# A change to a kernel

A Trainium2 kernel in Tile for eight cores. Each change is traced through the code before it is run; then its result is given, and at the end why.

## The inputs

From the reference program:

~~~python
D_MODEL = 1024
BATCH = 1
SEQ = 512
DEPTH = 1
HEAD_DIM = 64
POOL_WINDOWS = (2, 4, 8, 16)
POOL_WIDTH = D_MODEL // 4
POOL_GROUP = POOL_WIDTH // len(POOL_WINDOWS)
RWKV_WIDTH = 3 * D_MODEL // 8
RWKV_HEADS = RWKV_WIDTH // HEAD_DIM
DECAY_LORA = 64
ICLR_LORA = 64
GATE_LORA = 128
VRES_LORA = 32
RWKV_GN_EPS = 64e-5
RWKV_COLS = 3 * RWKV_WIDTH + DECAY_LORA + ICLR_LORA + GATE_LORA
MLSTM_WIDTH = D_MODEL - POOL_WIDTH - RWKV_WIDTH
MLSTM_HEADS = MLSTM_WIDTH // HEAD_DIM
MLSTM_CONV = 4
MLSTM_CHUNK = 64
MLSTM_COLS = 4 * MLSTM_WIDTH + 2 * MLSTM_HEADS
D_MIX = POOL_WIDTH + RWKV_WIDTH + MLSTM_WIDTH
D_IN = POOL_WIDTH + RWKV_COLS + MLSTM_COLS
N_EXPERTS = 32
TOP_K = 4
D_FF = D_MODEL
SWIGLU_LIMIT = 7.0
SWIGLU_ALPHA = 1.702
MOE_BLOCK = 256
LN_EPS = 1e-5
DEEPNORM_ALPHA = (2 * DEPTH) ** 0.25
DEEPNORM_BETA = (8 * DEPTH) ** -0.25
kernel_name = 'hybrid_pool_rwkv7_mlstm_moe_deepnorm'
F32 = jnp.float32
~~~

The reference program's inputs, by name, type and shape, before any split over the cores:

~~~text
x: bfloat16 [1, 512, 1024]
w_in: bfloat16 [1, 1024, 3212]
pool_w: bfloat16 [1, 4, 64, 64]
pool_scale: bfloat16 [1, 256]
rwkv_mu: bfloat16 [1, 1408]
rwkv_w0: bfloat16 [1, 384]
rwkv_w2: bfloat16 [1, 64, 384]
rwkv_a0: bfloat16 [1, 384]
rwkv_a2: bfloat16 [1, 64, 384]
rwkv_g2: bfloat16 [1, 128, 384]
rwkv_kk_scale: bfloat16 [1, 384]
rwkv_ka: bfloat16 [1, 384]
rwkv_rk: bfloat16 [1, 6, 64]
rwkv_lnx_g: bfloat16 [1, 384]
rwkv_lnx_b: bfloat16 [1, 384]
rwkv_v0: bfloat16 [0, 384]
rwkv_v1: bfloat16 [0, 1024, 32]
rwkv_v2: bfloat16 [0, 32, 384]
mlstm_conv_w: bfloat16 [1, 4, 768]
mlstm_conv_b: bfloat16 [1, 768]
mlstm_b_i: bfloat16 [1, 6]
mlstm_b_f: bfloat16 [1, 6]
mlstm_norm_g: bfloat16 [1, 384]
w_out: bfloat16 [1, 1024, 1024]
ln1_g: bfloat16 [1, 1024]
ln1_b: bfloat16 [1, 1024]
router_w: bfloat16 [1, 1024, 32]
router_b: bfloat16 [1, 32]
w_gate_up: bfloat16 [1, 32, 1024, 2048]
b_gate_up: bfloat16 [1, 32, 2048]
w_down: bfloat16 [1, 32, 1024, 1024]
b_down: bfloat16 [1, 32, 1024]
ln2_g: bfloat16 [1, 1024]
ln2_b: bfloat16 [1, 1024]
~~~

## The kernel

This version passes the check below. Parts that the changes do not touch are left out, as marked.

~~~python
import ml_dtypes
import numpy as np
import concourse.bass as bass
import concourse.tile as tile
from concourse import mybir
A = mybir.AluOpType
AF = mybir.ActivationFunctionType
F32 = mybir.dt.float32
BF = mybir.dt.bfloat16
ALPHA = 2.0 ** 0.25
CAP = 128
GROUPS = [list(range(8))]
def input_shard_spec():
    ax = ("core_a", "core_b", "hbm")
    return {
# ... lines 16 to 22 stand in the diff
    q, r = p // 64, p % 64
    same = (q[:, None] == q[None, :])
    le = (p[:, None] <= p[None, :])
    lt = (p[:, None] < p[None, :])
    cols = {}
    cols["ident"] = np.eye(128)
    cols["i2"] = (r[:, None] == np.arange(64)[None, :])
    cols["mus"] = same & lt
    cols["mui"] = same & le
    cols["mls"] = same & lt.T
    cols["obd"] = same
    cols["tri"] = lt
    cols["ones"] = np.ones((128, 128))
    cols["iota"] = np.tile(np.arange(CAP)[None, :], (128, 1))
    cols["caus"] = le
# ... lines 38 to 40 left out
    f["identf"] = np.eye(128)
    f["triinc"] = le
    f["onesf"] = np.ones((128, 128))
# ... lines 44 to 60 left out
def kernel(tc, ins, outs, dbg=None):
    nc = tc.nc
    mm = nc.tensor.matmul
    act = nc.scalar.activation
    dve, pool_e, sc = nc.vector, nc.gpsimd, nc.scalar
# ... lines 66 to 75 left out
    def openp(name, space="sb", bufs=1, **kw):
        g = (tc.sbuf_pool if space == "sb" else tc.psum_pool)(name=name, bufs=bufs, **kw)
        ctxs.append(g)
        return g, g.__enter__()
    _perg, per = openp("per")
# ... lines 81 to 83 left out
    def ps(name, dt=F32):
        return psp.tile([128, 512 if dt == F32 else 1024], dt, name=name, tag="ps")
    def bcast(ap, shape):
        return ap.to_broadcast(shape)
    cb = per.tile([128, ba.shape[1]], BF, name="cb")
    cf = per.tile([128, fa.shape[1]], F32, name="cf")
    def C(k):
        o, n = bo[k]
        return cb[:, o:o + n]
    def CF(k):
        o, n = fo[k]
        return cf[:, o:o + n]
    yall = per.tile([128, 8, 64], BF, name="yall")
    allh = per.tile([128, 4, 2, 512], BF, name="allh")
    gm = per.tile([128, 4, 4], F32, name="gm")
    hf = per.tile([128, 512], F32, name="hf")
    hb = per.tile([128, 512], BF, name="hb")
    lnp = per.tile([128, 4, 512], BF, name="lnp")
    rw = per.tile([128, 8, 32], F32, name="rw")
    rb = per.tile([128, 32], BF, name="rb")
# ... lines 104 to 110 stand in the diff
    Wp = prj[:, 9872:11920].rearrange("p (k t) -> p k t", k=8)
    x_sb = prj[:, 11920:16016].rearrange("p (k t) -> p k t", k=4)
    Wg = prj[:, 16016:16112].rearrange("p (k t) -> p k t", k=8)
    wo = wp.tile([128, 8, 1024], BF, name="wdn", tag="wdn", bufs=1)
    mixg, mx = openp("mix")
    tpg, tp = openp("tmp", bufs=2)
    pw = mx.tile([64, 138], BF, name="pw")
    cw = mx.tile([128, 5], BF, name="cw")
    mugd = mx.tile([128, 1], BF, name="mugd")
    bif = mx.tile([128, 2], BF, name="bif")
    rows = mx.tile([128, 3, 64], BF, name="rows")
    w2bd = mx.tile([128, 2, 128], BF, name="w2bd")
    g2 = mx.tile([128, 64], BF, name="g2")
    pwt = mx.tile([128, 2, 64], BF, name="pwt")
    psc = mx.tile([128, 2], BF, name="psc")
# ... lines 126 to 148 left out
    def hsl(name):
        return ins[name][0, bass.ds(h * 64, 64)].unsqueeze(1)
    with nc.allow_non_contiguous_dma(reason="small params"):
# ... lines 152 to 161 left out
        lg_(out=mugd[:], in_=ins["rwkv_mu"][0, 1280:1408].unsqueeze(1))
        for j, n in enumerate(("mlstm_b_i", "mlstm_b_f")):
            lg_(out=bif[:, j:j + 1], in_=ins[n][0, bass.ds(h, 1)].partition_broadcast(128))
        for j in range(2):
            lg_(out=cw[64 * j:64 * j + 64, 0:4], in_=ins["mlstm_conv_w"][0, :, bass.ds(h * 64 + 384 * j, 64)].rearrange("t c -> c t"))
            lg_(out=cw[64 * j:64 * j + 64, 4:5], in_=ins["mlstm_conv_b"][0, bass.ds(h * 64 + 384 * j, 64)].unsqueeze(1))
    def late_loads():
# ... lines 169 to 175 left out
        for j, n in enumerate(("rwkv_lnx_g", "rwkv_lnx_b", "mlstm_norm_g")):
            ld(out=rows[:, j, :], in_=ins[n][0, bass.ds(h * 64, 64)].partition_broadcast(128))
    def later_loads():
        ld(out=rwb[:], in_=ins["router_w"][0, :, :].rearrange("(k p) e -> p k e", p=128))
        for dh in range(2):
            ld(out=xr[64 * dh:64 * dh + 64, :], in_=ins["x"][0, bass.ds(pid * 64, 64), 512 * dh:512 * dh + 512])
        for j, n in enumerate(("ln1_g", "ln1_b", "ln2_g", "ln2_b")):
            for dh in range(2):
                ld(out=lnp[64 * dh:64 * dh + 64, j, :], in_=ins[n][0, 512 * dh:512 * dh + 512].partition_broadcast(64))
        ld(out=rb[:], in_=ins["router_b"][0, :].partition_broadcast(128))
        ld(out=bgu_r[:], in_=ins["b_gate_up"][0, :, :].rearrange("e (b f) -> (e b) f", f=128))
        ld(out=bdn[:], in_=ins["b_down"][0, :, :])
    wgu, wdn, wld = [None] * 4, [None] * 4, []
    def wdma(out, in_):
# ... lines 190 to 192 left out
        wld.append(i)
# ... lines 194 to 213 left out
    man = tc.manual_schedule(engines={mybir.EngineType.Activation})
    f2 = lambda a: a.rearrange("p a b -> p (a b)")
    ident = C("ident")
    ALL = slice(0, 128)
    Hs = [slice(0, 64), slice(64, 128)]
    def t32(name, tag=None, dt=F32):
        return mx.tile([128, 4, 64], dt, name=name, tag=tag or name)
# ... lines 221 to 228 left out
    eps = mx.tile([128, 4], F32, name="eps")
    for j, v in enumerate((64e-5, 1e-5, 1.0, float(15 * np.log(2.0)))):
        dve.memset(eps[:, j:j + 1], v)
    mh = per.tile([128, 4], F32, name="mh")
    dve.memset(mh[:], -0.5)
    Va = mx.tile([128, 4, 65], BF, name="Va")
    dve.memset(Va[:, :, 64:65], 1.0)
    man.__enter__()
    nc.scalar.preload_act_table_set("exp_and_others")
    n_ev = 0
    for b in range(4):
        for kh in range(2):
            pt = ps("xt", BF)
            for k4 in range(4):
                k = kh * 4 + k4
                nc.tensor.transpose(pt[:, k4 * 128:(k4 + 1) * 128], x_sb[:, b, k * 128:(k + 1) * 128], ident)
            dst = xT[:, kh * 4:kh * 4 + 4, 16 + 128 * b:144 + 128 * b]
            src = pt[:, 0:512].rearrange("p (k t) -> p k t", k=4)
            if n_ev % 2:
                sc.copy(dst, src)
# ... lines 249 to 252 left out
    mm(pp[:, 0:138], lhsT=C("dup")[0:64, :], rhs=pw[:], start=True, stop=True)
    par = mx.tile([128, 10], F32, name="par")
    dve.tensor_copy(par[:], pp[:, 0:10])
    for g in range(2):
        sc.copy(w2bd[Hs[g], :, Hs[g]], pp[Hs[g], 10:138].rearrange("p (j n) -> p j n", j=2))
    par2 = mx.tile([128, 10], F32, name="par2")
    dve.tensor_scalar(par2[:], par[:], -1.0, 1.0, op0=A.mult, op1=A.add)
# ... lines 260 to 262 left out
    dve.tensor_scalar(kab[:], par[:, 8:9], -0.5, 1.0, op0=A.mult, op1=A.add)
# ... lines 264 to 267 left out
        pt = ps(name)
# ... lines 269 to 273 left out
    def mix(v, i, out_list):
        t = tp.tile([128, 4, 64], F32, name="mixt", tag="mixt")
        act(t[:], v[:, :, 0:64], AF.Copy, scale=par[:, i:i + 1])
        for (o, s) in out_list:
            dve.scalar_tensor_tensor(o, v[s, :, 1:65], par2[s, i:i + 1], t[s], op0=A.mult, op1=A.add)
# ... lines 279 to 285 left out
    act(thb[:], wdm[:], AF.Tanh)
    kp = proj_par(64, "k")
    zp = ps("zp")
    mm(zp[:, 256:512], lhsT=w2bd[:, 1, :], rhs=f2(adm[:]), start=True, stop=True, skip_group_check=True)
    mm(zp[:, 0:256], lhsT=w2bd[:, 0, :], rhs=f2(thb[:]), start=True, stop=True, skip_group_check=True)
    tw, ta = t32("tw"), t32("ta")
    act(f2(tw[:]), zp[:, 0:256], AF.Tanh, scale=0.5, bias=hpar[:, 5:6])
    act(f2(ta[:]), zp[:, 256:512], AF.Tanh, scale=0.5, bias=hpar[:, 6:7])
    km = t32("km")
    mix(kp, 1, [(km[:], ALL)])
    lw = t32("lw")
    cdec = -0.5 * float(np.exp(-0.5))
    dve.tensor_scalar(lw[:], tw[:], cdec, cdec, op0=A.mult, op1=A.add)
    G = t32("G")
    dve.tensor_tensor_scan(f2(G[:]), C("rst"), f2(lw[:]), 0.0, op0=A.mult, op1=A.add)
    Gm1 = t32("Gm1", "tw")
    pool_e.tensor_tensor(Gm1[:], G[:], lw[:], op=A.subtract)
    sqk = t32("sqk", dt=BF)
    act(sqk[:], km[:], AF.Square, scale=par[:, 7:8])
    rp = proj_par(0, "r")
    vp = proj_par(128, "v")
    sp_ = ps("ssum")
    mm(sp_[:, 0:256], lhsT=C("obd"), rhs=f2(sqk[:]), start=True, stop=True)
    kq = t32("kq")
    pool_e.tensor_scalar(kq[:], ta[:], hpar[:, 8:9], kab[:], op0=A.mult, op1=A.add)
    ssm = t32("ssm", "lw")
    rm = t32("rm")
    eP, eN, ePm = t32("eP"), t32("eN"), t32("ePm")
    mix(rp, 0, [(rm[:], ALL)])
    mix(vp, 2, [(Vbd[s, :, s], s) for s in Hs])
    dve.tensor_scalar(f2(ssm[:]), sp_[:, 0:256], 1e-24, None, op0=A.max)
    cwf = mx.tile([128, 5], F32, name="cwf")
    dve.tensor_copy(cwf[:], cw[:])
    gdp = mx.tile([128, 2], F32, name="gdp")
# ... lines 320 to 378 stand in the diff
    bb = t32("bb")
    dve.scalar_tensor_tensor(bb[:], ta[:], 1.0, kkn[:], op0=A.add, op1=A.mult)
# ... lines 381 to 394 stand in the diff
        st = mx.tile([128, 4, 6], F32, name=name + "st")
        mv = mx.tile([128, 4, 2], F32, name=name + "mv")
        for p in range(4):
            dve.bn_stats(st[:, p, :], y[:, p, :])
# ... lines 399 to 406 stand in the diff
        return o
    def pool_gen():
        xo = mx.tile([128, 8, 80], BF, name="xo")
        pool_e.tensor_copy(xo[:], xT[:, :, bass.ds(pid * 64, 80)])
        yield
        pu = ps("pu")
        for j in range(2):
            for k in range(8):
                mm(pu[:, 80 * j:80 * j + 80], lhsT=Wp[:, k, 128 * j:128 * j + 128], rhs=xo[:, k, :], start=k == 0, stop=k == 7, skip_group_check=True)
        u0 = mx.tile([128, 2, 80], F32, name="u0")
        sc.copy(u0[:].rearrange("p a b -> p (a b)"), pu[:, 0:160])
        s2 = mx.tile([128, 2, 80], F32, name="s2")
        s4 = mx.tile([128, 2, 80], F32, name="s4")
        s8 = mx.tile([128, 80], F32, name="s8")
        s16 = mx.tile([128, 80], F32, name="s16")
        pool_e.tensor_tensor(s2[:, :, 1:80], u0[:, :, 1:80], u0[:, :, 0:79], op=A.add)
        pool_e.tensor_tensor(s4[:, :, 3:80], s2[:, :, 3:80], s2[:, :, 1:78], op=A.add)
        yield
        pool_e.tensor_tensor(s8[:, 7:80], s4[:, 1, 7:80], s4[:, 1, 3:76], op=A.add)
        pool_e.tensor_tensor(s16[:, 15:80], s8[:, 15:80], s8[:, 7:72], op=A.add)
        dp = mx.tile([128, 2, 64], F32, name="dp")
        for j, g, srcw in ((0, 0, s2[0:64, 0, 16:80]), (0, 1, s4[64:128, 0, 16:80]), (1, 0, s8[0:64, 16:80]), (1, 1, s16[64:128, 16:80])):
            pool_e.tensor_tensor(dp[Hs[g], j, :], srcw, rct[Hs[g], j, :], op=A.mult)
        yield
        dpb = mx.tile([128, 2, 64], BF, name="dpb")
        pool_e.tensor_tensor(dpb[:], dp[:], u0[:, :, 16:80], op=A.subtract)
        pscf = mx.tile([128, 2], F32, name="pscf")
        pool_e.tensor_copy(pscf[:], psc[:])
        yield
        py = ps("py")
        for j in range(2):
            for g in range(2):
                mm(py[Hs[g], 64 * j:64 * j + 64], lhsT=pwt[Hs[g], j, :], rhs=dpb[Hs[g], j, :], start=True, stop=True, skip_group_check=True)
        yield
        for j in range(2):
            act(yP[:, j, :], py[:, 64 * j:64 * j + 64], AF.Copy, scale=pscf[:, j:j + 1])
# ... lines 443 to 453 stand in the diff
        mm(pF[:, 0:4], lhsT=CF("triinc"), rhs=lf[:], start=True, stop=False, skip_group_check=True)
        for j in range(3):
            mm(pF[:, j + 1:4], lhsT=CF("onesf"), rhs=lf[:, j:j + 1].to_broadcast([128, 3 - j]), start=False, stop=j == 2, skip_group_check=True)
        yield
        Ft = mx.tile([128, 4], F32, name="Ft")
        dve.tensor_copy(Ft[:], pF[:, 0:4])
        beta = mx.tile([128, 4], F32, name="beta")
        dve.tensor_tensor(beta[:], gif[:, 0, :], Ft[:], op=A.subtract)
        pB = ps("pB")
        for j in range(4):
            mm(pB[0:1, 128 * j:128 * j + 128], lhsT=beta[:, j:j + 1], rhs=CF("identf"), start=True, stop=True, skip_group_check=True)
        yield
        br = mx.tile([1, 512], F32, name="br", tag="t2kz")
        sc.copy(br[:], pB[0:1, :])
        yield
# ... lines 469 to 471 left out
        mm(pU[:], lhsT=CF("onesf")[0:1, :], rhs=mu[:], start=True, stop=True)
        pmt = ps("pmt")
        for j in range(4):
            mm(pmt[:, j:j + 1], lhsT=mu[0:1, 128 * j:128 * j + 128], rhs=CF("onesf")[0:1, 0:1], start=True, stop=True, skip_group_check=True)
        yield
        emt = mx.tile([128, 4], F32, name="emt")
        dve.tensor_tensor(emt[:], Ft[:], pmt[:, 0:4], op=A.add)
        act(emt[:], emt[:], AF.Exp, scale=-1.0)
# ... lines 480 to 483 left out
        yield
        edb = mx.tile([128, 4, 128], BF, name="edb")
        act(edb[:], ed[:], AF.Exp, scale=-1.0)
        yield
        for j in range(4):
            pool_e.tensor_tensor(Em[:, j, 128 * j:128 * j + 128], edb[:, j, :], C("caus"), op=A.mult)
            if j < 3:
                act(Em[:, j, 128 * j + 128:512], pU[:, 128 * j + 128:512], AF.Exp, scale=-1.0, bias=beta[:, j:j + 1])
                yield
        pN = ps("pN")
        for j in range(4):
            pt = ps("sc")
            n = 512 - 128 * j
            mm(pt[:, 0:n], lhsT=KTm[:, 128 * j:128 * j + 128], rhs=QTm[:, 128 * j:512], start=True, stop=True)
            yield
            dve.scalar_tensor_tensor(Em[:, j, 128 * j:512], pt[:, 0:n], 1.0 / 32.0, Em[:, j, 128 * j:512], op0=A.mult, op1=A.mult)
            yield
        for t in range(4):
            for s in range(t + 1):
                mm(pN[:, 65 * t:65 * t + 65], lhsT=Em[:, s, 128 * t:128 * t + 128], rhs=Va[:, s, :], start=(s == 0), stop=s == t, skip_group_check=True)
        n3 = pN[:, 0:260].rearrange("p (a b) -> p a b", a=4)
        yield
        dn = mx.tile([128, 4], F32, name="dn")
        act(dn[:], n3[:, :, 64], AF.Abs)
        dve.tensor_tensor(dn[:], dn[:], emt[:], op=A.max)
        dve.reciprocal(dn[:], dn[:])
        hm = t32("hm", "lw")
        dve.tensor_tensor(hm[:], n3[:, :, 0:64], dn[:].unsqueeze(2).to_broadcast([128, 4, 64]), op=A.mult)
        yield
        dump("hm", hm[:])
        ho = gnorm(hm, "gm_", 1)
        pool_e.tensor_tensor(so[:], so[:], rows[:, 2:3, :].to_broadcast([128, 4, 64]), op=A.mult)
# ... lines 516 to 529 stand in the diff
    pt = ps("scN")
    for p in range(4):
        mm(pt[:, 128 * p:128 * p + 128], lhsT=ARbd[:, p, 0, :], rhs=Bbd[:, p, :], start=True, stop=True, skip_group_check=True)
    N_ = tp.tile([128, 4, 128], BF, name="N_", tag="N_", bufs=1)
    dve.tensor_tensor(N_[:], pt[:].rearrange("p (a b) -> p a b", a=4), C("mls").unsqueeze(1).to_broadcast([128, 4, 128]), op=A.mult)
    for j in range(2):
        pt = ps("scB")
        for u in range(2):
            p = 2 * j + u
            mm(pt[:, 256 * u:256 * u + 256], lhsT=Bbd[:, p, :], rhs=ARbd[:, p, :, :].rearrange("p a b -> p (a b)"), start=True, stop=True, skip_group_check=True)
        dve.tensor_tensor(SB[:, 2 * j:2 * j + 2, :], pt[:].rearrange("p (a b) -> p a b", a=2), msk.to_broadcast([128, 2, 256]), op=A.mult)
    Vt = mx.tile([128, 4, 64], BF, name="Vt")
    Bt = mx.tile([128, 4, 128], BF, name="Bt")
    Kt = mx.tile([128, 4, 128], BF, name="Kt")
    pt = ps("vt")
    for p in range(4):
        mm(pt[:, 64 * p:64 * p + 64], lhsT=Vbd[:, p, :], rhs=C("i2"), start=True, stop=True, skip_group_check=True)
    sc.copy(f2(Vt[:]), pt[:, 0:256])
    for j in range(2):
        pt = ps("scK")
        for u in range(2):
            p = 2 * j + u
            mm(pt[:, 256 * u:256 * u + 256], lhsT=Kbd[:, p, :], rhs=ARbd[:, p, :, :].rearrange("p a b -> p (a b)"), start=True, stop=True, skip_group_check=True)
        dve.tensor_tensor(SK[:, 2 * j:2 * j + 2, :], pt[:].rearrange("p (a b) -> p a b", a=2), msk.to_broadcast([128, 2, 256]), op=A.mult)
    pR = ps("pR")
    for p in range(4):
        mm(pR[:, 128 * p:128 * p + 64], lhsT=ARbd[:, p, 0, :], rhs=C("i2"), start=p == 0, stop=False, skip_group_check=True)
    for p in range(4):
        mm(pR[:, 128 * p + 64:128 * p + 128], lhsT=SK[:, p, 0:128], rhs=Vt[:, p, :], start=False, stop=True, skip_group_check=True)
    R = tp.tile([128, 4, 128], BF, name="R", tag="R")
    sc.copy(f2(R[:]), pR[:])
    curNT = SB[:, :, 0:128]
    curN = N_[:]
    pbon = [None]
    def tmaj(T, S):
        pt = ps("tt")
# ... lines 566 to 572 stand in the diff
            for g in range(2):
                for u in range(2):
                    p = 2 * g + u
                    mm(pq[g][:, 128 * u:128 * u + 128], lhsT=curN[:, p, :], rhs=curNT[:, p, :], start=True, stop=True, skip_group_check=True)
                    mm(pq[g][:, 256 + 128 * u:384 + 128 * u], lhsT=curNT[:, p, :], rhs=curN[:, p, :], start=True, stop=True, skip_group_check=True)
        for p in range(4):
            mm(pR[:, 128 * p:128 * p + 128], lhsT=curNT[:, p, :], rhs=R[:, p, :], start=False, stop=lv == 5, skip_group_check=True)
        if lv < 5:
            nn = tp.tile([128, 2, 4, 128], BF, name="nn", tag="NN")
            sc.copy(nn[:, :, 0:2, :], pq[0][:].rearrange("p (a b c) -> p a b c", a=2, b=2))
            dve.tensor_copy(nn[:, :, 2:4, :], pq[1][:].rearrange("p (a b c) -> p a b c", a=2, b=2))
# ... lines 584 to 596 stand in the diff
    for p in range(4):
        mm(pL[:, 16 + p:17 + p], lhsT=RKbd[:, p, :], rhs=C("ones")[:, 0:1], start=True, stop=True, skip_group_check=True)
    PL = mx.tile([64, 8], F32, name="PL")
    dve.tensor_copy(PL[:], pL[0:64, 0:8])
# ... lines 601 to 643 stand in the diff
    dump("yr", yr[:])
    bg(1)
    pg = ps("pg")
    for p in range(4):
        mm(pg[:, 64 * p:64 * p + 64], lhsT=sgd[:, 128 * p:128 * p + 128], rhs=g2[:], start=True, stop=True, skip_group_check=True)
    yo = gnorm(yr, "gr", 0)
    bg(2)
    dve.tensor_tensor(yo[:], yo[:], rows[:, 0:1, :].to_broadcast([128, 4, 64]), op=A.mult)
    dve.tensor_tensor(yo[:], yo[:], bv[:], op=A.add)
    dve.tensor_tensor(Yc[:, :, 0:64], yo[:], pg[:, 0:256].rearrange("p (a b) -> p a b", a=4), op=A.mult)
    for g_ in (ml, pg_):
        for _ in g_:
            pass
    dump("Yc", Yc[:])
    man.__exit__(None, None, None)
    yT = mx.tile([128, 8, 64], BF, name="yT")
    pt = ps("yt", BF)
    for p in range(4):
        nc.tensor.transpose(pt[:, 128 * p:128 * p + 128], Yc[:, p, :], ident)
    dve.tensor_copy(yT[:].rearrange("p a b -> p (a b)"), pt[:, 0:512])
    load_gu(2)
    with tc.collective(replica_groups=GROUPS, shared_outs=[yall[:]], sems=1) as cc:
        inc = cc.remote_dma_broadcast_einops(yall[:], yT[:], remote_sem=cc.sems[0], rearrange="R p S f -> S p R f")
        cc.wait_inc(cc.sems[0], inc, acquire=[yall[:]])
    pm = ps("pm")
    for k in range(8):
        for dh in range(2):
            l = yP[:, k, :] if k < 2 else yall[:, k - 2, :]
            mm(pm[64 * dh:64 * dh + 64, :], lhsT=l, rhs=wo[:, k, 512 * dh:512 * dh + 512], start=k == 0, stop=k == 7)
    z = mx.tile([128, 512], F32, name="z", tag="t2kz")
    dve.scalar_tensor_tensor(z[:], xr[:], ALPHA, pm[:], op0=A.mult, op1=A.add)
    def ln_stats(zt, pl, name, use_pow):
        st = pl.tile([128, 6], F32, name=name + "s")
        mv = pl.tile([128, 4], F32, name=name + "m")
        dve.bn_stats(st[:], zt[:])
        dve.bn_aggr(mv[:, 0:2], st[:])
        dve.scalar_tensor_tensor(mv[:, 2:3], mv[:, 0:1], mv[:, 0:1], mv[:, 1:2], op0=A.mult, op1=A.add)
        pa = ps(name + "p")
        mm(pa[:, 0:3], lhsT=CF("avg"), rhs=mv[:, 0:3], start=True, stop=True)
        ms = pl.tile([128, 3], F32, name=name + "q")
        dve.tensor_copy(ms[:], pa[:, 0:3])
        nv = pl.tile([128, 2], F32, name=name + "v")
        dve.scalar_tensor_tensor(nv[:, 0:1], ms[:, 0:1], ms[:, 0:1], ms[:, 2:3], op0=A.mult, op1=A.subtract)
        if use_pow:
            dve.tensor_scalar(nv[:, 0:1], nv[:, 0:1], -1.0, 1e-5, op0=A.mult, op1=A.add)
            pool_e.tensor_tensor(nv[:, 1:2], nv[:, 0:1], mh[:, 0:1], op=A.pow)
        else:
# ... lines 691 to 697 stand in the diff
    pool_e.tensor_tensor(hf[:], z[:], lnp[:, 1, :], op=A.add)
    dump("hf", hf[:])
    with tc.collective(replica_groups=GROUPS, shared_outs=[allh[:]], sems=1) as cc:
        inc = sum(cc.remote_dma_broadcast_einops(allh[:, :, dh, :], hb[64 * dh:64 * dh + 64, :], remote_sem=cc.sems[0], repeat="R (p i) f -> S (R p) i f", sizes={"p": 16}) for dh in range(2))
        cc.wait_inc(cc.sems[0], inc, acquire=[allh[:]])
    pt = ps("hT")
    for j in range(4):
        nc.tensor.transpose(pt[:, 128 * j:128 * j + 128], hf[:, 128 * j:128 * j + 128], CF("identf"))
    hT = mx.tile([128, 4, 128], F32, name="hT", tag="t2k")
    sc.copy(f2(hT[:]), pt[:])
    plg = ps("plg")
    for dh in range(2):
        for j in range(4):
            mm(plg[0:64, 0:32], lhsT=hT[:, j, 64 * dh:64 * dh + 64], rhs=rw[:, dh * 4 + j, :], start=(dh == 0 and j == 0), stop=(dh == 1 and j == 3))
    lg = mx.tile([64, 32], F32, name="lg")
    dve.tensor_tensor(lg[:], plg[0:64, 0:32], rb[0:64, :], op=A.add)
    t8 = mx.tile([64, 8], F32, name="t8")
    dve.max(t8[:], lg[:])
    nm = mx.tile([64, 1], F32, name="nm")
    dve.tensor_scalar(nm[:], t8[:, 0:1], -1.0, None, op0=A.mult)
    ge = mx.tile([64, 32], F32, name="ge")
    act(ge[:], lg[:], AF.Exp, bias=nm[:])
    gs = mx.tile([64, 2], F32, name="gs")
    dve.scalar_tensor_tensor(ge[:], lg[:], t8[:, 3:4], ge[:], op0=A.is_ge, op1=A.mult, accum_out=gs[:, 0:1])
    dve.reciprocal(gs[:, 1:2], gs[:, 0:1])
    gt_ = mx.tile([64, 32], F32, name="gt_")
    dve.tensor_scalar(gt_[:], ge[:], gs[:, 1:2], None, op0=A.mult)
    dump("gt", gt_[:])
# ... lines 726 to 731 stand in the diff
    dve.tensor_scalar(bgu1[:], bgu[:], 1.0, None, op0=A.add)
    for g_ in (tpg, mixg):
        g_.__exit__(None, None, None)
        ctxs.remove(g_)
    _wp2g, wp2 = openp("wts2")
    load_dn(0), load_dn(1)
    _, mp = openp("moe")
    M = mp.tile([128, 4, 4], BF, name="M")
    dve.tensor_scalar(M[:], gm[:], 0.0, None, op0=A.is_gt)
    gmb = mp.tile([128, 4, 4], BF, name="gmb")
# ... lines 742 to 784 stand in the diff
        wg, wd = wgu[e], wdn[e]
        ac = ep.tile([128, 8, CAP], BF, name="ac", tag="ac")
        for qd in range(2):
            pgl, pli = ps("pgl"), ps("pli")
            for pt_, base in ((pgl, 0), (pli, 8)):
# ... lines 790 to 796 stand in the diff
            for u in range(4):
                b = 16 * e + 4 * qd + u
                dve.tensor_scalar(g[:, u, :], pgl[:, 128 * u:128 * u + 128], bgu[:, b:b + 1], 7.0, op0=A.add, op1=A.min)
            act(sg[:], g[:], AF.Sigmoid, scale=1.702)
            for u in range(4):
                b = 16 * e + 8 + 4 * qd + u
# ... lines 803 to 844 stand in the diff
        inc = cc.remote_dma_broadcast_einops(fin[:], ob[:], remote_sem=cc.sems[0], repeat="R p f -> S p R f")
        cc.wait_inc(cc.sems[0], inc, acquire=[fin[:]])
    for dh in range(2):
        o_ = outs[0][0, :, 512 * dh:512 * dh + 512].rearrange("(r t) f -> t r f", r=8)
        (nc.sync if dh else nc.scalar).dma_start(out=o_, in_=fin[64 * dh:64 * dh + 64, :, :])
    for g_ in reversed(ctxs):
        g_.__exit__(None, None, None)
~~~

## The check

Each version is built for the chip and then run in the instruction-level simulator with its race detector on. The run must end, and the outputs must be finite and agree with the reference within bounds. A version can fail by a data race, a semaphore race, a deadlock, NaN or inf, wrong values, a read of memory that it has not written, or a refusal by the build. The simulator fills memory that was never written with NaN and refuses most reads of bytes that still belong to an earlier tile. Tile gives a tile its slot at its first write; tiles of one tag take their slots in the order in which the code first writes them, while other ready work may be reordered; a deadlock over slots is found when the kernel is built.

## Change 1, to the kernel above

~~~diff
--- before.py
+++ after.py
@@ -16,7 +16,6 @@
         "w_gate_up": (None, ax, None, None),
         "w_down": (None, ax, None, None),
         "b_gate_up": (None, ax, None),
-        "b_down": (None, ax, None),
     }
 def _consts():
     p = np.arange(128)
@@ -104,7 +103,8 @@
     bgu_r = per.tile([64, 128], BF, name="bgu_r")
     bgu = per.tile([128, 64], F32, name="bgu")
     bgu1 = per.tile([128, 64], F32, name="bgu1")
-    bdn = per.tile([4, 1024], BF, name="bdn")
+    bdn = per.tile([32, 1024], BF, name="bdn")
+    gT = per.tile([32, 64], BF, name="gT")
     prj = wp.tile([128, 16384], BF, name="wgu", tag="wgu", bufs=3)
     xT = prj[:, 0:4224].rearrange("p (k t) -> p k t", k=8)
     Wh = prj[:, 4224:9872].rearrange("p (k t) -> p k t", k=8)
@@ -320,59 +320,57 @@
     dve.tensor_copy(gdp[:, 0:1], mugd[:])
     dve.tensor_scalar(gdp[:, 1:2], mugd[:], -1.0, 1.0, op0=A.mult, op1=A.add)
     sgd = mx.tile([128, 512], BF, name="sgd")
-    def gate_half(hf_):
+    def gate_gen(hf_):
         gp = ps("gd")
         for k in range(8):
             mm(gp[:, 0:257], lhsT=Wh[:, k, 320:448], rhs=xT[:, k, 15 + 256 * hf_:272 + 256 * hf_], start=k == 0, stop=k == 7)
+        yield
         gt = tp.tile([128, 256], F32, name="gt", tag="mixt")
         act(gt[:], gp[:, 0:256], AF.Copy, scale=gdp[:, 0:1])
         dve.scalar_tensor_tensor(gt[:], gp[:, 1:257], gdp[:, 1:2], gt[:], op0=A.mult, op1=A.add)
+        yield
         act(gt[:], gt[:], AF.Tanh, scale=0.5)
         pool_e.tensor_scalar(sgd[:, 256 * hf_:256 * hf_ + 256], gt[:], 0.5, 0.5, op0=A.mult, op1=A.add)
+        yield
     QTm = mx.tile([64, 512], BF, name="QTm")
     KTm = mx.tile([64, 512], BF, name="KTm")
-    def conv_half(hf_):
+    def conv_gen(hf_):
         qp = ps("qk")
         for k in range(8):
             mm(qp[:, 0:259], lhsT=Wh[:, k, 448:576], rhs=xT[:, k, 13 + 256 * hf_:272 + 256 * hf_], start=k == 0, stop=k == 7)
+        yield
         u = tp.tile([128, 256], F32, name="cu", tag="cu")
         act(u[:], qp[:, 0:256], AF.Identity, scale=cwf[:, 0:1], bias=cwf[:, 4:5])
         for i in range(1, 4):
             dve.scalar_tensor_tensor(u[:], qp[:, i:i + 256], cwf[:, i:i + 1], u[:], op0=A.mult, op1=A.add)
+            if i == 2:
+                yield
+        yield
         eu = tp.tile([128, 256], F32, name="eu", tag="cu")
         act(eu[:], u[:], AF.Tanh, scale=0.5)
         for d, s in ((QTm, Hs[0]), (KTm, Hs[1])):
             dve.scalar_tensor_tensor(d[:, 256 * hf_:256 * hf_ + 256], eu[s], 1.0, u[s], op0=A.add, op1=A.mult)
+        yield
     for g in range(2):
         pool_e.tensor_copy(Wh[:, :, 704 + g:705 + g], Wg[:, :, bass.ds(h + 6 * g, 1)])
     so = t32("so")
     gif = mx.tile([128, 2, 4], F32, name="gif")
     biff = mx.tile([128, 2], F32, name="biff")
-    dve.tensor_copy(biff[:], bif[:])
-    def vo_half(j):
+    pool_e.tensor_copy(biff[:], bif[:])
+    v3s = []
+    for j in range(2):
         vp2 = ps("vo")
         v3 = vp2[:, 0:260].rearrange("p (a b) -> p a b", a=2)
         for u in range(2):
             b = 2 * j + u
             for k in range(8):
                 mm(v3[:, u, :], lhsT=xT[:, k, 16 + 128 * b:144 + 128 * b], rhs=Wh[:, k, 576:706], start=k == 0, stop=k == 7)
-        sc.copy(Va[:, 2 * j:2 * j + 2, 0:64], v3[:, :, 0:64])
-        act(so[:, 2 * j:2 * j + 2, :], v3[:, :, 64:128], AF.Tanh, scale=0.5)
-        for g in range(2):
-            dve.tensor_scalar(gif[:, g, 2 * j:2 * j + 2], v3[:, :, 128 + g], biff[:, g:g + 1], None, op0=A.add)
-    vo_half(0)
-    gate_half(0)
-    vo_half(1)
-    gate_half(1)
-    conv_half(0)
-    conv_half(1)
-    for b_ in range(4):
-        pool_e.tensor_scalar(so[:, b_, :], so[:, b_, :], 0.5, 0.5, op0=A.mult, op1=A.add)
+        v3s.append(v3)
     nc.scalar.preload_act_table_set("natural_log_exp_and_others")
+    act(ePm[:], Gm1[:], AF.Exp)
+    act(eN[:], G[:], AF.Exp, scale=-1.0)
     act(ssm[:], ssm[:], AF.Ln, scale=float(2.0 ** 30))
     act(ssm[:], ssm[:], AF.Exp, scale=-0.5, bias=eps[:, 3:4])
-    act(ePm[:], Gm1[:], AF.Exp)
-    act(eN[:], G[:], AF.Exp, scale=-1.0)
     act(eP[:], G[:], AF.Exp)
     kkn = t32("kkn")
     dve.scalar_tensor_tensor(kkn[:], km[:], par[:, 7:8], ssm[:], op0=A.mult, op1=A.mult)
@@ -381,14 +379,27 @@
     for s in Hs:
         dve.scalar_tensor_tensor(ARbd[s, :, 0, s], kkn[s], -1.0, ePm[s], op0=A.mult, op1=A.mult)
         dve.scalar_tensor_tensor(Bbd[s, :, s], bb[s], 0.5, eN[s], op0=A.mult, op1=A.mult)
-    dve.tensor_tensor(kq[:], km[:], kq[:], op=A.mult)
+    pool_e.tensor_tensor(kq[:], km[:], kq[:], op=A.mult)
     for s in Hs:
         dve.tensor_tensor(ARbd[s, :, 1, s], rm[s], eP[s], op=A.mult)
         pool_e.tensor_tensor(Kbd[s, :, s], kq[s], eN[s], op=A.mult)
+    ab = mx.tile([128, 4], F32, name="ab")
+    for j in range(2):
+        for g in range(2):
+            dve.tensor_scalar(gif[:, g, 2 * j:2 * j + 2], v3s[j][:, :, 128 + g], biff[:, g:g + 1], None, op0=A.add)
+    dve.scalar_tensor_tensor(ab[:], gif[:, 1, :], -1.0, gif[:, 1, :], op0=A.mult, op1=A.max)
+    act(ab[:], ab[:], AF.Exp, scale=-1.0)
+    act(ab[:], ab[:], AF.Ln, bias=eps[:, 2:3])
+    nc.scalar.preload_act_table_set("exp_and_others")
+    for j in range(2):
+        act(so[:, 2 * j:2 * j + 2, :], v3s[j][:, :, 64:128], AF.Tanh, scale=0.5)
+        sc.copy(Va[:, 2 * j:2 * j + 2, 0:64], v3s[j][:, :, 0:64])
     rmk = t32("rmk", "tw")
     pool_e.tensor_scalar(rmk[:], rm[:], par[:, 9:10], None, op0=A.mult)
     for s in Hs:
         pool_e.tensor_tensor(RKbd[s, :, s], rmk[s], kq[s], op=A.mult)
+    for b_ in range(4):
+        pool_e.tensor_scalar(so[:, b_, :], so[:, b_, :], 0.5, 0.5, op0=A.mult, op1=A.add)
     dump("G", G[:])
     Yc = mx.tile([128, 4, 128], BF, name="Yc")
     def gnorm(y, name, ei):
@@ -399,8 +410,8 @@
         for p in range(4):
             dve.bn_aggr(mv[:, p, :], st[:, p, :])
         rs = mx.tile([128, 4], F32, name=name + "rs")
-        act(rs[:], mv[:, :, 1], AF.Ln, bias=eps[:, ei:ei + 1])
-        act(rs[:], rs[:], AF.Exp, scale=-0.5)
+        dve.tensor_scalar(rs[:], mv[:, :, 1], (64e-5, 1e-5)[ei], None, op0=A.add)
+        pool_e.tensor_tensor(rs[:], rs[:], mh[:], op=A.pow)
         o = t32(name + "o")
         for p in range(4):
             dve.tensor_scalar(o[:, p, :], y[:, p, :], mv[:, p, 0:1], rs[:, p:p + 1], op0=A.subtract, op1=A.mult)
@@ -443,11 +454,6 @@
         yield
     yP = mx.tile([128, 2, 64], BF, name="yP")
     def ml_gen():
-        ab = mx.tile([128, 4], F32, name="ab")
-        dve.scalar_tensor_tensor(ab[:], gif[:, 1, :], -1.0, gif[:, 1, :], op0=A.mult, op1=A.max)
-        act(ab[:], ab[:], AF.Exp, scale=-1.0)
-        act(ab[:], ab[:], AF.Ln, bias=eps[:, 2:3])
-        yield
         lf = mx.tile([128, 4], F32, name="lf")
         dve.scalar_tensor_tensor(lf[:], gif[:, 1, :], 0.0, ab[:], op0=A.min, op1=A.subtract)
         pF = ps("pF")
@@ -516,14 +522,16 @@
         yield
         dve.tensor_tensor(Yc[:, :, 64:128], ho[:], so[:], op=A.mult)
         yield
-    ml, pg_ = ml_gen(), pool_gen()
+    def side_gen():
+        for g in (conv_gen(0), conv_gen(1), pool_gen(), gate_gen(0), gate_gen(1)):
+            yield from g
+    ml, pg_ = ml_gen(), side_gen()
     def bg(n=1, which=None):
         for _ in range(n):
             try:
                 next(which or ml)
             except StopIteration:
                 pass
-    bg(2)
     msk = cb[:, bo["mus"][0]:bo["mus"][0] + 256].unsqueeze(1)
     SB = mx.tile([128, 4, 256], BF, name="SB")
     SK = mx.tile([128, 4, 256], BF, name="SK")
@@ -566,7 +574,7 @@
         for p in range(4):
             mm(pt[:, 128 * p:128 * p + 128], lhsT=S[:, p, :], rhs=ident, start=True, stop=True, skip_group_check=True)
         sc.copy(f2(T[:]), pt[:])
-    bg(1, pg_)
+    bg(2)
     for lv in range(6):
         if lv < 5:
             pq = [ps("sq0"), ps("sq1")]
@@ -584,13 +592,12 @@
             curNT, curN = nn[:, 0], nn[:, 1]
         R = tp.tile([128, 4, 128], BF, name="R", tag="R")
         dve.tensor_copy(f2(R[:]), pR[:])
-        bg(2)
+        bg(1)
+        bg(2, pg_)
         if lv == 0:
             tmaj(Bt, Bbd)
         elif lv == 1:
             tmaj(Kt, Kbd)
-        elif lv < 6:
-            bg(1, pg_)
     pL = ps("pL")
     for q in range(2):
         mm(pL[0:64, 4 * q:4 * q + 4], lhsT=CF("identf")[:, 64 * q:64 * q + 64], rhs=eP[:, :, 63], start=True, stop=True, skip_group_check=True)
@@ -601,43 +608,56 @@
     bon = mx.tile([128, 4], F32, name="bon")
     dve.tensor_copy(bon[:], pL[:, 16:20])
     pS = ps("pS")
-    for c in range(8):
+    def s_terms(c):
         p, q = c // 2, c % 2
         mm(pS[0:64, 64 * c:64 * c + 64], lhsT=Bt[:, p, 64 * q:64 * q + 64], rhs=R[:, p, 64:128], start=c == 0, stop=False, skip_group_check=True)
         mm(pS[0:64, 64 * c:64 * c + 64], lhsT=Kt[:, p, 64 * q:64 * q + 64], rhs=Vt[:, p, :], start=False, stop=c == 0, skip_group_check=True)
+    MT = mx.tile([64, 4, 128], BF, name="MT")
+    QT = mx.tile([64, 4, 128], BF, name="QT")
+    St = mx.tile([64, 8, 64], BF, name="St")
+    def s_step(c):
+        p, q = c // 2, c % 2
+        if c > 0:
+            mm(pS[0:64, 64 * c:64 * c + 64], lhsT=MT[:, p, 64 * q:64 * q + 64], rhs=St[:, c, :], start=False, stop=True, skip_group_check=True)
+        dve.tensor_scalar(St[:, c + 1, :], pS[0:64, 64 * c:64 * c + 64], PL[:, 4 * q + p:4 * q + p + 1], None, op0=A.mult)
+    s_terms(0)
+    s_step(0)
     pM = ps("pM")
     for p in range(4):
         o = slice(128 * p, 128 * p + 128)
         mm(pM[0:64, o], lhsT=C("i2"), rhs=ident, start=True, stop=False, skip_group_check=True)
         mm(pM[0:64, o], lhsT=R[:, p, 0:64], rhs=Bt[:, p, :], start=False, stop=True, skip_group_check=True)
-    MT = mx.tile([64, 4, 128], BF, name="MT")
     sc.copy(f2(MT[:]), pM[0:64, :])
+    s_terms(1)
+    s_terms(2)
+    s_step(1)
     pQ = ps("pQ")
     for p in range(4):
         o = slice(128 * p, 128 * p + 128)
         mm(pQ[0:64, o], lhsT=C("i2"), rhs=ARbd[:, p, 1, :], start=True, stop=False, skip_group_check=True)
         mm(pQ[0:64, o], lhsT=R[:, p, 0:64], rhs=SB[:, p, 128:256], start=False, stop=True, skip_group_check=True)
-    QT = mx.tile([64, 4, 128], BF, name="QT")
-    St = mx.tile([64, 8, 64], BF, name="St")
+    sc.copy(f2(QT[:]), pQ[0:64, :])
+    s_step(2)
     pY = ps("pY")
     for p in range(4):
         mm(pY[:, 64 * p:64 * p + 64], lhsT=SB[:, p, 128:256], rhs=R[:, p, 64:128], start=p == 0, stop=False, skip_group_check=True)
         mm(pY[:, 64 * p:64 * p + 64], lhsT=SK[:, p, 128:256], rhs=Vt[:, p, :], start=False, stop=False, skip_group_check=True)
     bv = t32("bv", "eN")
-    for c in range(8):
+    pool_e.tensor_tensor(bv[:], Vt[:], bon[:].unsqueeze(2).to_broadcast([128, 4, 64]), op=A.mult)
+    pool_e.tensor_tensor(bv[:], bv[:], rows[:, 1:2, :].to_broadcast([128, 4, 64]), op=A.add)
+    def y_step(c):
         p, q = c // 2, c % 2
+        mm(pY[64 * q:64 * q + 64, 64 * p:64 * p + 64], lhsT=QT[:, p, 64 * q:64 * q + 64], rhs=St[:, c, :], start=False, stop=True, skip_group_check=True)
+    for c in range(3, 8):
+        s_terms(c) if c < 7 else None
         if c < 7:
-            if c > 0:
-                mm(pS[0:64, 64 * c:64 * c + 64], lhsT=MT[:, p, 64 * q:64 * q + 64], rhs=St[:, c, :], start=False, stop=True, skip_group_check=True)
-            dve.tensor_scalar(St[:, c + 1, :], pS[0:64, 64 * c:64 * c + 64], PL[:, 4 * q + p:4 * q + p + 1], None, op0=A.mult)
-        if c == 0:
-            sc.copy(f2(QT[:]), pQ[0:64, :])
-            pool_e.tensor_tensor(bv[:], Vt[:], bon[:].unsqueeze(2).to_broadcast([128, 4, 64]), op=A.mult)
-            pool_e.tensor_tensor(bv[:], bv[:], rows[:, 1:2, :].to_broadcast([128, 4, 64]), op=A.add)
-        else:
-            mm(pY[64 * q:64 * q + 64, 64 * p:64 * p + 64], lhsT=QT[:, p, 64 * q:64 * q + 64], rhs=St[:, c, :], start=False, stop=True, skip_group_check=True)
-        bg(1)
+            s_step(c)
+        if c == 3:
+            y_step(1)
+        y_step(c - 1)
+        bg(2)
         bg(1, pg_)
+    y_step(7)
     pool_e.tensor_copy(rw[:], rwb[:])
     yr = t32("yr", "ePm")
     sc.copy(f2(yr[:]), pY[:, 0:256])
@@ -691,7 +711,7 @@
             act(nv[:, 1:2], nv[:, 0:1], AF.Ln, scale=-1.0, bias=eps[:, 1:2])
             act(nv[:, 1:2], nv[:, 1:2], AF.Exp, scale=-0.5)
         return ms[:, 0:1], nv[:, 1:2]
-    mean, rstd = ln_stats(z, mx, "l1", False)
+    mean, rstd = ln_stats(z, mx, "l1", True)
     dve.tensor_scalar(z[:], z[:], mean, rstd, op0=A.subtract, op1=A.mult)
     dve.tensor_tensor(z[:], z[:], lnp[:, 0, :], op=A.mult)
     dve.tensor_tensor(hb[:], z[:], lnp[:, 1, :], op=A.add)
@@ -726,6 +746,9 @@
     with tc.collective(replica_groups=GROUPS, shared_outs=[gm[:]], sems=1) as cc:
         inc = cc.remote_dma_broadcast_einops(gm[:], gt_[:], remote_sem=cc.sems[0], rearrange="R (p i) (S e) -> S (R p) i e", sizes={"p": 16})
         cc.wait_inc(cc.sems[0], inc, acquire=[gm[:]])
+    pt = ps("gT")
+    nc.tensor.transpose(pt[0:32, 0:64], gt_[:], CF("identf")[0:64, 0:64])
+    sc.copy(gT[:], pt[0:32, 0:64])
     pt = ps("bg", BF)
     nc.tensor.transpose(pt[:, 0:64], bgu_r[:], ident[0:64, 0:64])
     dve.tensor_copy(bgu[:], pt[:, 0:64])
@@ -742,43 +765,52 @@
     dve.tensor_copy(gmb[:], gm[:])
     pr = ps("pr")
     f3 = lambda a: a.rearrange("p a b -> p (a b)")
-    mm(pr[:, 0:16], lhsT=C("tri"), rhs=f3(M[:]), start=True, stop=False, skip_group_check=True)
+    for i in range(4):
+        mm(pr[:, 16:20], lhsT=C("ones"), rhs=M[:, i, :], start=i == 0, stop=i == 3, skip_group_check=True)
+    mm(pr[:, 0:16], lhsT=C("tri"), rhs=f3(M[:]), start=False, stop=False, skip_group_check=True)
     for j in range(3):
         mm(pr[:, 4 * (j + 1):16].rearrange("p (a b) -> p a b", b=4), lhsT=C("ones"), rhs=M[:, j:j + 1, :].to_broadcast([128, 3 - j, 4]), start=False, stop=j == 2, skip_group_check=True)
     pos = mp.tile([128, 16], F32, name="pos")
     dve.tensor_scalar(pos[:], f3(M[:]), -4096.0, 4096.0, op0=A.mult, op1=A.add)
     dve.tensor_tensor(pos[:], pos[:], pr[:, 0:16], op=A.add)
+    cnt = mp.tile([1, 4], mybir.dt.int32, name="cnt")
+    dve.tensor_scalar(cnt[:], pr[0:1, 16:20], 1.0, float(CAP), op0=A.max, op1=A.min)
+    pe = nc.tensor
+    pman = tc.manual_schedule(engines={mybir.EngineType.PE})
+    pman.__enter__()
+    regs = []
+    for e in range(4):
+        v = pe.value_load(cnt[0:1, e:e + 1], min_val=1, max_val=CAP)
+        sr = pe.shape_register(e)
+        pe.move_shape([sr], [[(1, v)]])
+        regs.append(sr)
     P = mp.tile([128, 4, 4, CAP], BF, name="P", tag="P")
-    for i in range(4):
-        for e in range(4):
-            dve.tensor_scalar(P[:, i, e, :], C("iota"), pos[:, 4 * i + e:4 * i + e + 1], None, op0=A.is_equal)
-    xe = mp.tile([128, 8, 4, CAP], BF, name="xe", tag="xe")
-    for db in range(8):
-        pt = ps("xg")
-        for i in range(4):
-            mm(pt[:], lhsT=allh[:, i, db // 4, (db % 4) * 128:(db % 4) * 128 + 128], rhs=P[:, i, :, :].rearrange("p a b -> p (a b)"), start=i == 0, stop=i == 3)
-        d_ = xe[:, db, :, :].rearrange("p a b -> p (a b)")
-        if db % 2:
-            sc.copy(d_, pt[:])
-        else:
-            dve.tensor_copy(d_, pt[:])
-    pt = ps("gc")
+    xe = mp.tile([128, 4, 8, CAP], BF, name="xe", tag="xe")
+    PT = mp.tile([128, 4, 4, 128], BF, name="PT")
+    gc = mp.tile([128, 4], F32, name="gc")
     for e in range(4):
         for i in range(4):
-            mm(pt[:, e:e + 1], lhsT=P[:, i, e, :], rhs=gmb[:, i, e:e + 1], start=(e == 0 and i == 0), stop=i == 3, skip_group_check=True)
-    gc = mp.tile([128, 4], F32, name="gc")
-    dve.tensor_copy(gc[:], pt[:, 0:4])
-    PT = mp.tile([128, 4, 4, 128], BF, name="PT")
-    for e in range(4):
+            dve.tensor_scalar(P[:, e, i, :], C("iota"), pos[:, 4 * i + e:4 * i + e + 1], None, op0=A.is_equal)
+    def gather(e):
+        for dh in range(2):
+            pt = ps("xg")
+            for j in range(4):
+                for i in range(4):
+                    mm(pt[:, 128 * j:128 * j + 128].shape_from_register(regs[e]), lhsT=allh[:, i, dh, j * 128:j * 128 + 128], rhs=P[:, e, i, :].shape_from_register(regs[e]), start=i == 0, stop=i == 3, skip_group_check=True)
+            d_ = xe[:, e, 4 * dh:4 * dh + 4, :].rearrange("p a b -> p (a b)")
+            if dh:
+                sc.copy(d_, pt[:])
+            else:
+                dve.tensor_copy(d_, pt[:])
+    def selt(e):
         pt = ps("ptr", BF)
         for i in range(4):
-            nc.tensor.transpose(pt[:, 128 * i:128 * i + 128], P[:, i, e, :], ident)
+            nc.tensor.transpose(pt[:, 128 * i:128 * i + 128], P[:, e, i, :], ident)
+        pg2 = ps("gc")
+        for i in range(4):
+            mm(pg2[:, 0:1], lhsT=P[:, e, i, :], rhs=gmb[:, i, e:e + 1], start=i == 0, stop=i == 3, skip_group_check=True)
         sc.copy(f3(PT[:, e, :, :]), pt[:, 0:512])
-    gT = mp.tile([4, 4, 128], BF, name="gT", tag="gT")
-    pt = ps("gT", BF)
-    for i in range(4):
-        nc.tensor.transpose(pt[0:4, 128 * i:128 * i + 128], gmb[:, i, :], ident)
-    dve.tensor_copy(f3(gT[:]), pt[0:4, 0:512])
+        dve.tensor_copy(gc[:, e:e + 1], pg2[:, 0:1])
     oe = mp.tile([128, 4, 1024], BF, name="oe")
     _, ep = openp("ex", bufs=2)
     def ffn(e):
@@ -790,7 +822,7 @@
                 for u in range(4):
                     blk = base + 4 * qd + u
                     for k in range(8):
-                        mm(pt_[:, 128 * u:128 * u + 128], lhsT=wg[:, k, 128 * blk:128 * blk + 128], rhs=xe[:, k, e, :], start=k == 0, stop=k == 7, skip_group_check=True)
+                        mm(pt_[:, 128 * u:128 * u + 128].shape_from_register(regs[e]), lhsT=wg[:, k, 128 * blk:128 * blk + 128], rhs=xe[:, e, k, :].shape_from_register(regs[e]), start=k == 0, stop=k == 7, skip_group_check=True)
             g = ep.tile([128, 4, 128], F32, name="g", tag="g")
             l = ep.tile([128, 4, 128], F32, name="l", tag="l", bufs=1)
             sg = ep.tile([128, 4, 128], F32, name="sg", tag="sg", bufs=1)
@@ -803,42 +835,50 @@
                 dve.tensor_scalar(l[:, u, :], pli[:, 128 * u:128 * u + 128], bgu1[:, b:b + 1], 8.0, op0=A.add, op1=A.min)
             pool_e.tensor_tensor(g[:], g[:], sg[:], op=A.mult)
             dve.scalar_tensor_tensor(ac[:, 4 * qd:4 * qd + 4, :], l[:], -6.0, g[:], op0=A.max, op1=A.mult)
+            if qd == 0 and e < 3:
+                gather(e + 1)
+                selt(e)
         for hf_ in range(2):
             po = ps("po")
             for f in range(8):
                 mm(po[:], lhsT=ac[:, f, :], rhs=wd[:, f, 512 * hf_:512 * hf_ + 512], start=f == 0, stop=f == 7)
             act(oe[:, e, 512 * hf_:512 * hf_ + 512], po[:], AF.Copy, scale=gc[:, e:e + 1])
+    gather(0)
     ffn(0)
     load_gu(3), load_dn(2)
     ffn(1)
     load_dn(3)
     ffn(2)
     ffn(3)
+    selt(3)
     yp = mp.tile([128, 4, 1024], BF, name="yp")
     rcv = mp.tile([128, 8, 512], BF, name="rcv", tag="xe2")
-    for i in range(4):
-        for hf_ in range(2):
-            fs = slice(512 * hf_, 512 * hf_ + 512)
-            py2 = ps("py2")
-            mm(py2[:], lhsT=gT[:, i, :], rhs=bdn[:, fs], start=True, stop=False)
-            for e in range(4):
-                mm(py2[:], lhsT=PT[:, e, i, :], rhs=oe[:, e, fs], start=False, stop=e == 3)
-            if hf_:
-                sc.copy(yp[:, i, fs], py2[:])
-            else:
-                dve.tensor_copy(yp[:, i, fs], py2[:])
-    with tc.collective(replica_groups=GROUPS, shared_outs=[rcv[:]], sems=1) as cc:
-        inc = sum(cc.remote_dma_broadcast_einops(rcv[64 * dh:64 * dh + 64, :, :], yp[:, :, 512 * dh:512 * dh + 512], remote_sem=cc.sems[0], rearrange="R (S p) i f -> S (p i) R f", sizes={"p": 16}) for dh in range(2))
-        cc.wait_inc(cc.sems[0], inc, acquire=[rcv[:]])
+    with tc.collective(replica_groups=GROUPS, shared_outs=[rcv[:]], sems=2) as cc:
+        for dh in range(2):
+            fs = slice(512 * dh, 512 * dh + 512)
+            for i in range(4):
+                py2 = ps("py2")
+                for e in range(4):
+                    mm(py2[:], lhsT=PT[:, e, i, :], rhs=oe[:, e, fs], start=e == 0, stop=e == 3)
+                if i % 2:
+                    sc.copy(yp[:, i, fs], py2[:])
+                else:
+                    dve.tensor_copy(yp[:, i, fs], py2[:])
+            inc = cc.remote_dma_broadcast_einops(rcv[64 * dh:64 * dh + 64, :, :], yp[:, :, fs], remote_sem=cc.sems[dh], rearrange="R (S p) i f -> S (p i) R f", sizes={"p": 16})
+        for dh in range(2):
+            cc.wait_inc(cc.sems[dh], inc, acquire=[rcv[64 * dh:64 * dh + 64, :, :]])
+    pman.__exit__(None, None, None)
     pz = ps("pz")
+    for dh in range(2):
+        mm(pz[64 * dh:64 * dh + 64, :], lhsT=gT[:], rhs=bdn[:, 512 * dh:512 * dh + 512], start=True, stop=False, skip_group_check=True)
     for r in range(8):
-        mm(pz[:], lhsT=ident, rhs=rcv[:, r, :], start=r == 0, stop=r == 7)
+        mm(pz[:], lhsT=ident, rhs=rcv[:, r, :], start=False, stop=r == 7, skip_group_check=True)
     z2 = mp.tile([128, 512], F32, name="z2", tag="P")
     dve.scalar_tensor_tensor(z2[:], hf[:], ALPHA, pz[:], op0=A.mult, op1=A.add)
     mean, rstd = ln_stats(z2, mp, "l2", True)
     dve.tensor_scalar(z2[:], z2[:], mean, rstd, op0=A.subtract, op1=A.mult)
     dve.tensor_tensor(z2[:], z2[:], lnp[:, 2, :], op=A.mult)
-    ob = mp.tile([128, 512], BF, name="ob", tag="gT")
+    ob = mp.tile([128, 512], BF, name="ob")
     dve.tensor_tensor(ob[:], z2[:], lnp[:, 3, :], op=A.add)
     fin = mp.tile([128, 8, 512], BF, name="fin", tag="xe")
     with tc.collective(replica_groups=GROUPS, shared_outs=[fin[:]], sems=1) as cc:
~~~

### Trace

1. The diff, hunk by hunk.
 - Spec: `b_down` loses its shard entry. `bdn` goes from `[4,1024]` to `[32,1024]`, and `gT [32,64]` moves to pool `per`.
 - Mixer: `gate_half`, `conv_half` and `vo_half` become `gate_gen`, `conv_gen` and an inline loop that keeps two `vo` PSUM tiles in `v3s`. The writers of `sgd`, `QTm` and `KTm` move.
 - `Exp`, `Ln` and `Tanh` calls are reordered. `ab`, `so` and `Va` are filled before `ml_gen`, and `biff` and `kq` go to GpSimd.
 - `gnorm` and `l1` use `pow` on GpSimd with `mh`.
 - `side_gen` chains conv, pool and gate generators. The `bg` counts change.
 - The state recurrence is split into `s_terms`, `s_step` and `y_step` on `pS` and `pY`.
 - MoE: gate transpose into `gT`; counts in `pr[:,16:20]`; `cnt`; PE registers; new `P` and `xe` layouts; `gather` and `selt`.
 - Output: two semaphores for `rcv`; bias through `pz`; `ob` loses its tag.

2. `b_down`. Unsharded, `ins["b_down"][0,:,:]` has 32 rows, which fits `bdn[32,1024]`. `gt_` is `[64,32]`, so the fp32 transpose gives `[32,64]`, copied into `gT`. The product `gT.T @ bdn` is 64 local tokens by 512 columns, on partitions `64*dh` of `pz`, and the `rcv` rows `(p i)` are the same local tokens. Each core adds the bias of its own tokens once, and `py2` no longer adds it. Shapes and values agree.

3. `pz` flags. The two bias matmuls have `start=True` on partitions 0-63 and 64-127. The Trainium skill's PSUM page limits the clearing to the bank in the quadrants written, so the second does not clear the first. The eight `ident` matmuls then add with `start=False`. Closed.

4. `pr` flags. `mm(pr[:, 16:20], ... start=i == 0` clears the bank's bits, and i=1..3 accumulate. `pr[:, 0:16]` with `start=False` finds clear bits and overwrites; the j=0..2 matmuls add columns 4:16, 8:16, 12:16. The positions are as before.

5. State recurrence. `s_terms(0)` starts the bank `pS`; columns of c=1..6 meet clear bits on first write. `s_step(0)` writes `St[:,1]`, `s_step(1)` writes `St[:,2]` after `MT` is copied and `s_terms(1)` is issued, and `s_step(2)` writes `St[:,3]`. In the loop c=3..6 write `St[:,4..7]`; c=7 does no step. `y_step(1)` and `y_step(2)` run at c=3, `y_step(3)` to `y_step(6)` at c=4..7, and `y_step(7)` follows. Each of 1..7 runs once with its `St` written earlier. Closed.

6. `QTm` and `KTm`: does `ml_gen` read them before the conv generators write them? `conv_gen` yields after the matmuls, at i=2, after the loop and at the end: 4 yields, so both halves need 8 side steps. `bg(2, pg_)` gives 2 per level, so 8 are done after lv=3. In `ml_gen` the printed yields before the first score matmul number nine: after `pF`, `pB`, `br`, `pmt`, the `emt` part, `edb`, and j=0,1,2. The read comes no earlier than step 10. By the end of lv=5 `ml` has had 2+6=8 steps, and its tenth comes in the c=3 trip. Order holds.

7. `sgd`: do the gate generators finish before the readers? The reader is `mm(pg[:, 64 * p:64 * p + 64], lhsT=sgd[:, 128 * p:128 * p + 128], ...)`, placed after `bg(1)` and before the draining loop `for g_ in (ml, pg_)`. For p=2 and 3 it reads columns 256:384 and 384:512, written only by `sgd[:, 256 * hf_:256 * hf_ + 256]` with hf_=1.
 Steps needed: conv 4+4=8. `pool_gen` yields after `xo`, `s4`, `dp`, `pscf`, the `py` matmuls, and after the `yP` copies (the `yield` that opens the hunk at line 443): 6, total 14. `gate_gen` has 3 each: `gate_gen(0)` takes steps 15-17, its `sgd` write in step 17. `gate_gen(1)` takes 18-20, its `sgd` write in step 20.
 Steps given: the old `bg(1, pg_)` before the loop is now `bg(2)` on `ml`, and the old `elif lv < 6` call is removed. The level loop gives 6*2=12. The loop `for c in range(3, 8)` gives `bg(1, pg_)` five times: 17. The `bg(1)` before `pg` steps `ml`. `gnorm` and `bg(2)` come after `pg`.
 So 17 steps have run when `pg` is traced. Last trips: step 16 falls at c=6, step 17 at c=7. `gate_gen(1)` has not issued even its projection matmul. `sgd[:,256:512]` has no earlier writer, and its name appears nowhere else in the printed lines.

8. Could scheduling still put the write first? Tile derives dependences from accesses in trace order, so a write traced later becomes a write after the read and waits for it. PE therefore reads the right half unwritten on every schedule. The simulator either holds NaN there or bytes of an earlier tile.

9. `gather`. The matmuls write `v = cnt` columns of each 128-column block, through `shape_from_register`, while `sc.copy(d_, pt[:])` and `dve.tensor_copy(d_, pt[:])` read all 512. With 512 tokens, top 4 of 32 experts, the mean count is 64, so for j=0..3 columns about 64..127 of each block are not written by this tile. They belong to earlier `ps` tiles, and `pgl` and `pli` in `ffn` have the same tails. Zero columns of `P` mask finite leftovers later, but the read itself is of foreign bytes. It is a second fault of the same class, later in the run.

10. Remaining places. `pow` on GpSimd takes `rs` and `mh`, both `[128,4]` in SBUF with `mh` set to -0.5: legal there. `cc.sems[dh]` are separate, each waited with its own `inc`. `rcv` halves are disjoint partitions. `v3s` hold two of the `ps` tiles until the `Tanh` and copies; the pool's buffer count is in left-out lines.

11. Forecast: the recurrence, bias and count arithmetic hold. The first fault met is expected to be the `pg` matmul at p=2, reading `sgd` columns that only step 20 of `side_gen` would write after only 17 steps. It is certain on every schedule and precedes the MoE tails of step 9. A refusal for an unwritten read is the likely form, with NaN as the alternative.

Verdict before the run: it reads memory that it has not written, or goes out of bounds (chance of passing: 4 in 100).

### Result

The version read memory that it had not written, or went out of bounds.

~~~text
concourse.bass_interp.WorkerFailure: Worker process crashed during simulation: 1 (exit code 1), 2 (exit code 1), 3 (exit code 1), 4 (exit code 1), 5 (exit code 1), 6 (exit code 1), 7 (exit code 1), 8 (exit code 1)
Worker 1 raised RuntimeError: Attempt to read data for sbuf tensor sgd_442 (id: 72) accessed memory that's uninitialized
(The other workers' errors are in this exception's `raised`, and on stderr.)
~~~

## Trying a fix

Step 7: `sgd_442` is `sgd`, whose columns 256:512 `pg` reads three side steps early. Two kindred reads are mended: step 9's tails of `xg`, `pgl` and `pli`, and `gc[:, 3:4]`, which `ffn(3)` reads before `selt(3)` writes it.

~~~diff
--- before.py
+++ after.py
@@ -664,4 +664,5 @@
     dump("yr", yr[:])
     bg(1)
+    bg(3, pg_)
     pg = ps("pg")
     for p in range(4):
@@ -795,4 +796,5 @@
         for dh in range(2):
             pt = ps("xg")
+            dve.memset(pt[:], 0.0)
             for j in range(4):
                 for i in range(4):
@@ -819,4 +821,6 @@
         for qd in range(2):
             pgl, pli = ps("pgl"), ps("pli")
+            dve.memset(pgl[:], 0.0)
+            dve.memset(pli[:], 0.0)
             for pt_, base in ((pgl, 0), (pli, 8)):
                 for u in range(4):
@@ -850,6 +854,6 @@
     load_dn(3)
     ffn(2)
+    selt(3)
     ffn(3)
-    selt(3)
     yp = mp.tile([128, 4, 1024], BF, name="yp")
     rcv = mp.tile([128, 8, 512], BF, name="rcv", tag="xe2")
~~~

Three more side steps make 20, so both `sgd` halves are written before `pg`; `pS` and `pY` have had their last use by then, so one more gate tile should find a slot. The memsets define every tail, and `P` masks it later. `selt(3)` needs only `P` and `gmb`. The risks are the order of first writes with PE under manual scheduling, and an unseen fault in the register-shaped matmuls or the two-semaphore collective. Chance of passing: 72 in 100.

The patched version passed the check.

The run confirms that the build and the simulator accept the four edits together; it was not run on a chip. The patch cures the `sgd` read with exactly the steps missing. No run tested the memsets or the moved `selt(3)` alone, so the need for them is not proven by a run. The matmuls of each of these tiles now wait for its memset. "`selt(3)` needs only `P` and `gmb`" is false: its transposes also take `ident`.

## Why change 1 failed

An unwritten read such as this matmul's is refused: the check lists such a read among the ways to fail. Tile follows the order traced, so it makes a write traced later wait for the read. In the passing kernel, `gate_half(0)` and `gate_half(1)` ran inline before the reader and filled all 512 columns. That p=2 is the failing read is likely; no columns are given. On a chip (not run) the failing version would multiply `yo` by a gate built from leftover bytes: harm.

The trace in hindsight. The forecast was right, and step 7 decided it; the recount agrees. One detail of step 10 is false: the two waits do not each have their own `inc`. The send loop rebinds `inc`, so both `cc.wait_inc(cc.sems[dh], inc, ...)` calls use the value from the second send. This does no harm, because the two sends differ only in the half they move and in their semaphore, and announce the same count. Step 8 left open NaN or an earlier tile's bytes; the message shows that the read was refused and calls the memory uninitialized. Step 6 rested on printed yields, and more in the left-out lines could only delay the `KTm` read. Step 10 left the `ps` slot count open; its lines are left out, though the runs show that the build succeeded.

Step 9's second fault, unwritten block tails read at full width, was not reached, because `sgd` stopped the simulation first. The patched version does not have it: `dve.memset` fills each `xg`, `pgl` and `pli` tile before its matmuls.

The trace missed a further read of the same kind. `ffn` scales its output by `gc[:, e:e + 1]`, and the condition `e < 3` leaves column 3 to the `selt(3)` that the failing version calls after `ffn(3)`. No run reached or isolated it; the order of the printed calls shows it, and the patched version swaps the two.

To carry over. When inline calls become generator steps, count, for each read, the steps that the writes of the bytes it reads need and the steps issued before it in trace order; a drain placed after that read does not help.
